# A change to a kernel

A Trainium2 kernel in raw Bass. Each change is traced through the code before it is run; then its result is given, and at the end why.

## The inputs

From the reference program:

~~~python
D_MODEL = 1024
BATCH = 1
SEQ = 1024
DEPTH = 1
ATTN_HEADS = 8
ATTN_HEAD_DIM = 64
ATTN_V_DIM = 2 * ATTN_HEAD_DIM
ROPE_THETA = 500000.0
ROPE_DIM = ATTN_HEAD_DIM // 4
Q_BLOCK = 128
GMLP_WIDTH = D_MODEL
GMLP_GROUPS = 8
GMLP_GROUP_DIM = GMLP_WIDTH // GMLP_GROUPS
GMLP_CHUNK = 128
PEER_HEADS = 8
PEER_KEYS = 128
PEER_EXPERTS = PEER_KEYS * PEER_KEYS
PEER_TOPK = 16
PEER_QDIM = 256
PEER_HALF = PEER_QDIM // 2
PEER_TOKEN_BLOCK = 128
NORM_EPS = 1e-6
N_MOD = 6
Q_COLS = ATTN_HEADS * 2 * ATTN_HEAD_DIM
K_COLS = ATTN_HEADS * 2 * ATTN_HEAD_DIM
V_COLS = ATTN_HEADS * ATTN_V_DIM
Z_COLS = 2 * GMLP_WIDTH
GATE_COLS = 2 * D_MODEL
IN_COLS = Q_COLS + K_COLS + V_COLS + Z_COLS + GATE_COLS
SPLITS = [Q_COLS, Q_COLS + K_COLS, Q_COLS + K_COLS + V_COLS, Q_COLS + K_COLS + V_COLS + Z_COLS]
kernel_name = "hybrid_diffattn_gmlp_peer_encoder"
~~~

The reference program's inputs, by name, type and shape:

~~~text
x: float32 [1, 1024, 1024]
c: float32 [1, 1024]
positions: int32 [1, 1024]
w_ada: float32 [1, 1024, 6144]
b_ada: float32 [1, 6144]
g_pre_mix: float32 [1, 1024]
g_post_mix: float32 [1, 1024]
w_in: float32 [1, 1024, 7168]
lambda_q1: float32 [1, 64]
lambda_k1: float32 [1, 64]
lambda_q2: float32 [1, 64]
lambda_k2: float32 [1, 64]
g_subln: float32 [1, 128]
w_attn_branch: float32 [1, 1024, 1024]
gmlp_ln_g: float32 [1, 1024]
gmlp_ln_b: float32 [1, 1024]
w_spatial: float32 [1, 8, 128, 128]
b_spatial: float32 [1, 8, 128]
w_gmlp_branch: float32 [1, 1024, 1024]
w_out: float32 [1, 1024, 1024]
g_pre_ffn: float32 [1, 1024]
g_post_ffn: float32 [1, 1024]
w_peer_q: float32 [1, 1024, 2048]
peer_sub_keys: float32 [1, 8, 2, 128, 128]
peer_u: float32 [1, 16384, 1024]
peer_v: float32 [1, 16384, 1024]
~~~

## The kernel

This version passes the check below. Parts that the changes do not touch are left out, as marked.

~~~python
import math
from contextlib import ExitStack
import numpy as np
import concourse.bass as bass
from concourse import mybir
F32 = mybir.dt.float32
F32R = mybir.dt.float32r
F16 = mybir.dt.float16
I32 = mybir.dt.int32
U32 = mybir.dt.uint32
ALU = mybir.AluOpType
ACT = mybir.ActivationFunctionType
AXX = mybir.AxisListType.X
P = 128
# ... lines 15 to 17 left out
TB = T // P
# ... lines 19 to 23 left out
KEYS = 128
# ... lines 25 to 32 left out
EARLY = 5 * TB
Q0, K0, V0, ZU0, ZV0, GA0, GG0 = 0, 8, 16, 24, 32, 40, 48
class Layer:
# ... lines 36 to 41 left out
    def sem(self, name):
        self.stage_sems.append(self.nc.alloc_semaphore(name=name))
        return self.stage_sems[-1]
# ... lines 45 to 51 left out
    def build(self):
        nc = self.nc
        with self.ctx:
# ... lines 55 to 63 left out
            self.psum = c.enter_context(nc.psum_tensor("psum", [P, 8, HALF], F32))
# ... lines 65 to 212 left out
    def mean_square(self, name, src, rstd, sq, total=None, summed_before=False):
        nc, ps = self.nc, self.psum
# ... lines 215 to 224 left out
        with ExitStack() as c:
# ... lines 226 to 229 left out
            with nc.Block() as block:
                @block.scalar
                def _(act):
# ... lines 233 to 240 left out
                    act.activation(rstd[:], ps[:, 2:4].rearrange("p b t -> p (b t)"), ACT.Copy).then_inc(copied, 1)
                @block.vector
                def _(dve):
# ... lines 244 to 250 left out
                    if summed_before:
                        parts = ps[:, 0, 0:KT * TB].rearrange("p (k b) -> p b k", b=TB)
# ... lines 253 to 255 left out
                    else:
                        dve.wait_ge(meaned, 1)
                        dve.tensor_scalar(token[:], ps[:, 0, 0:TB], EPS, None, ALU.add).then_inc(eps_added, 1)
# ... lines 259 to 263 left out
                def _(pe):
                    if make_total:
                        pe.wait_ge(summed, KT)
                    if not summed_before:
                        self.square_means(pe, ps[:, 0], total, self.ones_mean).then_inc(meaned, 1)
                    pe.wait_ge(on_diag, 1)
                    self.broadcast_rows(pe, [ps[:, 2], ps[:, 3]], diag).then_inc(spread, 1)
# ... lines 271 to 311 left out
    def projection(self, name, wt, first, x_hi, x_lo, tiles, act_out=None, dve_out=None, pe_after=None, dve_after=None, pool_program=None):
# ... lines 313 to 320 left out
        with ExitStack() as c:
# ... lines 322 to 325 left out
            with nc.Block() as block:
# ... lines 327 to 338 left out
                def _(act):
                    def split(j, s):
                        act.wait_ge(loaded[s], j * 8 + (16 - 8 * s))
                        act.wait_ge(product, j + 1)
                        act.activation(flat(w_hi, s), raw[:, s], ACT.Copy).then_inc(w_hi_done, 1)
# ... lines 344 to 347 left out
                    for s in range(2):
                        split(s, s)
                    if turns > 1:
                        with act.Fori(0, turns - 1) as it:
                            for s in range(2):
                                empty(it * 2 + s, s)
                                split(it * 2 + (2 + s), s)
# ... lines 355 to 357 left out
                def _(dve):
                    dve.sem_inc(w_split, 2)
                    def split(j, s):
                        dve.wait_ge(w_hi_done, j + 1)
                        dve.tensor_tensor(flat(w_lo, s), raw[:, s], flat(w_hi, s).bitcast(F32), ALU.subtract).then_inc(w_split, 1)
# ... lines 363 to 366 left out
                    for s in range(2):
                        split(s, s)
                    if dve_after is None:
                        with dve.Fori(0, turns - 1) as it:
                            for s in range(2):
                                empty(it * 2 + s, s)
                                split(it * 2 + (2 + s), s)
                        for s in range(2):
                            empty(tiles - 2 + s, s)
                    else:
                        empty(0, 0)
                        split(2, 0)
                        with dve.Fori(0, turns - 2) as it:
                            for s in range(2):
                                empty(it * 2 + (1 + s), 1 - s)
                                split(it * 2 + (3 + s), 1 - s)
                                dve_after(dve, it * 2 + s, s)
                        empty(tiles - 3, 1)
                        split(tiles - 1, 1)
# ... lines 386 to 392 left out
                def _(pe):
                    pe.sem_inc(product, 2)
                    pe.sem_inc(emptied, 2)
# ... lines 396 to 421 left out
    def attention(self, h_hi, h_lo):
        nc, w = self.nc, self.a["w_in"]
        ps = self.psum
        acc = [ps[:, 2 * s:2 * s + 2].rearrange("p b t -> p (b t)") for s in range(2)]
        turned = ps[:, 4:6].rearrange("p b t -> p (b t)")
        o_acc = ps[:, 6]
        job = ps[:, 7]
# ... lines 429 to 452 left out
        with ExitStack() as c:
# ... lines 454 to 495 left out
            with nc.Block() as block:
# ... lines 497 to 586 left out
                def _(dve):
                    dve.sem_inc(w_split, 2)
                    dve.sem_inc(x_split, 6)
                    dve.sem_inc(mixed, 2)
                    dve.sem_inc(a_split, 1)
# ... lines 592 to 679 left out
                def _(pe):
                    pe.sem_inc(projected, 4)
                    pe.sem_inc(exped, 2)
                    pe.sem_inc(a_turned, 2)
                    pe.sem_inc(out_summed, 1)
                    pe.sem_inc(out_copied, 1)
                    for half in range(2):
                        pe.sem_inc(stored[half], 16)
# ... lines 688 to 708 left out
                    def scores(h, b):
# ... lines 710 to 712 left out
                        for m in range(2):
                            own = map_rows[m]
                            pe.wait_ge(exped, h.at(2 * BPH, 2 * b + m + 1))
                            for half in range(2):
                                to = ps[:, 2 * m + half]
# ... lines 718 to 760 left out
    def to_scratch(self, name, first, tiles, func, dst, h_hi, h_lo, **others):
        stored = [self.sem(f"{name}_stored{i}") for i in range(2)]
        with ExitStack() as c:
# ... lines 764 to 769 left out
            with self.nc.Block() as block:
                @block.tensor
                def _(pe):
                    for s in range(2):
                        pe.sem_inc(stored[s], 16)
# ... lines 775 to 780 left out
    def gates(self, h_hi, h_lo):
# ... lines 782 to 789 left out
        with ExitStack() as c:
# ... lines 791 to 805 left out
            with nc.Block() as block:
# ... lines 807 to 814 left out
                def _(dve):
                    dve.sem_inc(multiplied, 2)
                    dve.sem_inc(dotted, 2)
# ... lines 818 to 830 left out
    def gmlp(self, h_hi, h_lo):
        nc, a, ps = self.nc, self.a, self.psum
        self.to_scratch("zu", ZU0, KT, ACT.Gelu_apprx_tanh, self.u_scr, h_hi, h_lo)
        with ExitStack() as c:
# ... lines 835 to 858 left out
            with nc.Block() as block:
                @block.tensor
                def _(pe):
                    for half in range(2):
                        last = pe.matmul(ps[:, half], self.ones_mean[:], total[:, half * HALF:(half + 1) * HALF], start=True, stop=True)
                    last.then_inc(mean_done, 1)
                @block.vector
                def _(dve):
                    dve.wait_ge(mean_done, 1)
                    for k in range(KT):
                        dve.tensor_tensor(zv[:, k], zv[:, k], ps[:, 0:2].rearrange("p b t -> p (b t)"), ALU.subtract).then_inc(centred, 1)
# ... lines 870 to 872 left out
    def spatial(self, zv, rstd, w, bias, tables):
        nc, a, ps = self.nc, self.a, self.psum
        G = KT
        turned = [ps[:, 2 * s:2 * s + 2].rearrange("p b t -> p (b t)") for s in range(2)]
        sv = [ps[:, 4 + 2 * s:6 + 2 * s].rearrange("p b t -> p (b t)") for s in range(2)]
# ... lines 878 to 892 left out
        with ExitStack() as c:
# ... lines 894 to 900 left out
            with nc.Block() as block:
# ... lines 902 to 942 left out
                def _(dve):
                    dve.sem_inc(gated, 2)
                    dve.sem_inc(biased, 2)
# ... lines 946 to 970 left out
                def _(pe):
                    pe.sem_inc(mixed, 2)
                    for s in range(2):
                        pe.sem_inc(stored[s], 16)
# ... lines 975 to 1007 left out
    def head_norm(self, o, hi, lo):
        nc, ps = self.nc, self.psum
# ... lines 1010 to 1020 left out
        with ExitStack() as c:
            sq = self.sb(c, "head_sq", [P, 2, T])
            token = self.sb(c, "head_token", [P, HEADS * TB])
            with nc.Block() as block:
# ... lines 1025 to 1041 left out
                def _(pe):
                    for h in range(HEADS):
                        pe.wait_ge(squared, h + 1)
                        self.square_means(pe, ps[:, 4], sq[:, h % 2], self.ones_head, h * TB).then_inc(meaned, 1)
                    for h in range(HEADS):
# ... lines 1047 to 1049 left out
                        self.broadcast_rows(pe, [ps[:, 2 * (h % 2)], ps[:, 2 * (h % 2) + 1]], sq[:, h % 2]).then_inc(spread, 1)
                @block.vector
                def _(dve):
# ... lines 1053 to 1057 left out
                    dve.tensor_scalar(token[:], ps[:, 4, 0:HEADS * TB], EPS, None, ALU.add).then_inc(eps_added, 1)
# ... lines 1059 to 1063 left out
                    for h in range(HEADS):
                        dve.wait_ge(spread, h + 1)
                        dve.scalar_tensor_tensor(o[:, h], o[:, h], self.subln_gain[:, 0:1],
                                                 ps[:, 2 * (h % 2):2 * (h % 2) + 2].rearrange("p b t -> p (b t)"),
# ... lines 1068 to 1081 left out
    def attention_branch(self, wide, x_hi, x_lo, sg_hi, sg_lo):
# ... lines 1083 to 1088 left out
        with ExitStack() as c:
# ... lines 1090 to 1099 left out
            def load_sg(pool, it, s):
                pool.wait_ge(sg_split, it * 2 + (s + 1))
                pool.sem_inc(held, 1)
                pool.dma_start(raw[:, s], self.sg_scr[bass.ds(it * 2 + s, 1)].rearrange("o p t -> (o p) t")).then_inc(sg_loaded[s], 16)
            with self.nc.Block() as block:
                @block.vector
                def _(dve):
                    dve.sem_inc(sg_split, 2)
# ... lines 1108 to 1130 left out
    def out_projection(self, wide, m_hi, m_lo, total):
        squared = self.sem("out_squared")
        summed = self.sem("out_summed")
        with ExitStack() as c:
# ... lines 1135 to 1143 left out
            with self.nc.Block() as block:
                @block.vector
                def _(dve):
                    dve.memset(total[:], 0.0).then_inc(summed, 1)
                    dve.sem_inc(summed, 1)
            self.projection("out", self.a["w_out"], 0, m_hi, m_lo, KT, act_out=act_out, dve_out=dve_out)
    def add_normed(self, name, y, coef, base_dram, x1, dst_dram, total=None, squares_too=False):
        nc, ps = self.nc, self.psum
# ... lines 1152 to 1157 left out
        with ExitStack() as c:
# ... lines 1159 to 1165 left out
            with nc.Block() as block:
# ... lines 1167 to 1183 left out
                if squares_too:
# ... lines 1185 to 1192 left out
                    def _(pe):
                        for k in range(KT):
                            pe.wait_ge(squared, k + 1)
                            self.square_means(pe, ps[:, 0], sq[:, k % 2], self.ones_mean, k * TB).then_inc(meaned, 1)
# ... lines 1197 to 1209 left out
    def side_tops(self, h2_hi, h2_lo, vals, idxs):
        nc, a, ps = self.nc, self.a, self.psum
# ... lines 1212 to 1220 left out
        with ExitStack() as c:
# ... lines 1222 to 1225 left out
                @block.sync
                def _(sp):
                    sp.dma_start(k_raw[:].rearrange("d s n -> d (s n)"), a["keysT"]).then_inc(keys_loaded, 16)
                @block.scalar
                def _(act):
                    act.wait_ge(keys_loaded, 16)
                    act.activation(k_hi[:], k_raw[:], ACT.Copy).then_inc(keys_hi_done, 1)
                @block.vector
                def _(dve):
                    dve.wait_ge(keys_hi_done, 1)
                    dve.tensor_tensor(k_lo[:], k_raw[:], k_hi[:].bitcast(F32), ALU.subtract).then_inc(keys_split, 1)
            q_hi = self.sb(c, "rq_hi_t", [P, 2, T], F32R)
            q_lo = self.sb(c, "rq_lo_t", [P, 2, T], F32R)
            work = self.sb(c, "rq_work", [P, TB, KEYS])
            top_v = self.sb(c, "rq_top_v", [P, TB, TOPK])
            top_i = self.sb(c, "rq_top_i", [P, TB, TOPK], U32)
            score = [ps[:, 4 + 2 * s:6 + 2 * s].rearrange("p b (c n) -> p (b c) n", n=KEYS) for s in range(2)]
            def act_out(act, j, s, acc, emptied):
                act.wait_ge(scored, j + 1)
                act.activation(q_hi[:, s], acc, ACT.Copy).then_inc(q_hi_done, 1)
            def dve_out(dve, j, s, acc, emptied):
                dve.wait_ge(q_hi_done, j + 1)
                dve.tensor_tensor(q_lo[:, s], acc, q_hi[:, s].bitcast(F32), ALU.subtract).then_inc(emptied, 1)
            def top(dve, j, s):
                n = [0]
                def all_so_far():
                    dve.wait_ge(tops, j * NTOPS + (n[0] + 2 * NTOPS))
                    dve.sem_inc(held, 1)
                def done(ins):
                    ins.then_inc(tops, 1)
                    n[0] += 1
                dve.wait_ge(scored, j + 3)
                all_so_far()
                for b in range(TB):
                    done(dve.max(top_v[:, b, 0:8], score[s][:, b]))
                all_so_far()
                for b in range(TB):
                    done(dve.match_replace(work[:, b], top_v[:, b, 0:8], score[s][:, b], LOWEST))
                for b in range(TB):
                    done(dve.max_index(top_i[:, b, 0:8], top_v[:, b, 0:8], score[s][:, b]))
                all_so_far()
                for b in range(TB):
                    done(dve.max(top_v[:, b, 8:16], work[:, b]))
                all_so_far()
                for b in range(TB):
                    done(dve.max_index(top_i[:, b, 8:16], top_v[:, b, 8:16], work[:, b]))
                all_so_far()
                done(dve.tensor_copy(vals[:, :, bass.ds(j, 1)].rearrange("p b o k -> p b (o k)"), top_v[:]))
                done(dve.tensor_copy(idxs[:, :, bass.ds(j, 1)].rearrange("p b o k -> p b (o k)"), top_i[:]))
                assert n[0] == NTOPS
            def pe_after(pe, j, s, emptied):
                pe.wait_ge(emptied, j + 3)
                pe.wait_ge(tops, j * NTOPS + NTOPS)
                kh = k_hi[:, bass.ds(j, 1)].rearrange("d o n -> d (o n)")
                kl = k_lo[:, bass.ds(j, 1)].rearrange("d o n -> d (o n)")
                for b in range(TB):
                    q = slice(b * P, (b + 1) * P)
                    pe.matmul(score[s][:, b], q_hi[:, s, q], kh, start=True, stop=False)
                    pe.matmul(score[s][:, b], q_hi[:, s, q], kl, start=False, stop=False)
                    last = pe.matmul(score[s][:, b], q_lo[:, s, q], kh, start=False, stop=True)
                last.then_inc(scored, 1)
            with nc.Block() as block:
                @block.vector
                def _(dve):
                    dve.sem_inc(tops, 2 * NTOPS)
                    dve.sem_inc(scored, 2)
            self.projection("rq", a["w_peer"], 0, h2_hi, h2_lo, SIDES, act_out=act_out, dve_out=dve_out,
                            pe_after=pe_after, dve_after=top)
    def scatter_weights(self, vals, idxs, h2_hi, h2_lo):
        nc, a, ps = self.nc, self.a, self.psum
        SEL = HEADS * TOPK
        GROUP, QUAD = 8, 4
        PIECES = 4
        GROUPS = P // GROUP
        QUADS = P // QUAD
        PER_BLOCK = EARLY // TB
        chain = self.sem("sc_chain")
        held = self.sem("sc_held")
        exp_in = self.sem("sc_exp_in")
        exp_out = self.sem("sc_exp_out")
# ... lines 1306 to 1311 stand in the diff
        iotas = self.sem("sc_iotas")
        u_loaded = self.sem("sc_u_loaded")
        u_hi_done = self.sem("sc_u_hi")
        u_split = self.sem("sc_u_split")
        hidden = self.sem("sc_hidden")
        gelu_done = self.sem("sc_gelu")
        h_stored = self.sem("sc_h_stored")
        hid = [ps[:, 2 * s:2 * s + 2].rearrange("p b t -> p (b t)") for s in range(2)]
        with ExitStack() as c:
            cand = self.sb(c, "sc_cand", [P, HEADS, TOPK, TOPK])
            cand2 = self.sb(c, "sc_cand2", [P, HEADS, TOPK * TOPK])
            best = self.sb(c, "sc_best", [P, HEADS, TOPK])
            pos = self.sb(c, "sc_pos", [P, HEADS, TOPK], U32)
            pos_i = self.sb(c, "sc_pos_i", [P, 2, SEL], U32)
            pos_h = self.sb(c, "sc_pos_h", [P, 2, SEL], F16)
            norm = self.sb(c, "sc_norm", [P, 2, HEADS])
            picks = self.sb(c, "sc_picks", [P, 3, SEL])
            scaled = self.sb(c, "sc_scaled", [SEL, P])
            key_pair = self.sb(c, "sc_key_pair", [SEL, 2, P])
            weight_h = self.sb(c, "sc_weight_h", [SEL, P], F16)
            parts = self.sb(c, "sc_weight_parts", [SEL, 2, P])
            iota16 = self.sb(c, "sc_iota16", [P, TOPK], F16)
            key_of = self.sb(c, "sc_key_of", [SEL, KEYS], F16)
            second = self.sb(c, "sc_second", [SEL, 2, GROUP, KEYS], F16)
            w_hi = self.sb(c, "sc_w_hi", [SEL, 2, GROUP, KEYS], F16)
            w_lo = self.sb(c, "sc_w_lo", [SEL, 2, GROUP, KEYS], F16)
            stage = self.sb(c, "sc_stage", [P, KEYS, P])
            u_raw = self.sb(c, "sc_u_raw", [P, D])
            u_hi = self.sb(c, "sc_u_hi_t", [P, 2, KT, P], F32R)
            u_lo = self.sb(c, "sc_u_lo_t", [P, 2, KT, P], F32R)
            gelu = self.sb(c, "sc_gelu_t", [P, T])
            flat = lambda w, s: w[:, s].rearrange("p k n -> p (k n)")
            with nc.Block() as block:
                @block.sync
                def _(sp):
                    dst = self.route_scr.rearrange("i j (b t) -> b j i t", t=P)
                    def load(at):
                        sp.dma_start(u_raw[:], a["peer_uT"][bass.ds(at, 1)].rearrange("o p n -> (o p) n")).then_inc(u_loaded, 16)
                    def blocks_loads(b):
                        snap = sp.snap if not isinstance(b, int) else (lambda value: value)
                        chunk = [snap(b * PER_BLOCK + i) for i in (4, 5, 6)]
                        free = [snap(b * PER_BLOCK + (i + 1)) for i in (4, 5, 6)]
                        for i in range(3):
                            sp.wait_ge(u_split, free[i])
                            load(chunk[i])
                    def store(at, piece):
                        k = slice(piece * KEYS // PIECES, (piece + 1) * KEYS // PIECES)
                        sp.dma_start(dst[bass.ds(at, 1), :, k].rearrange("o j i t -> (o j) i t"), stage[:, k]).then_inc(stored, 16)
                    load(0)
                    for j in range(1, 4):
                        sp.wait_ge(u_split, j + 1)
                        load(j)
                    with sp.Fori(0, TB - 1) as b:
                        at = sp.snap(b + 0)
                        blocks_loads(b)
                        ready = sp.snap(b * QUADS + (QUADS + 4))
                        next_chunk = [sp.snap(b * PER_BLOCK + i) for i in (7, 8)]
                        next_free = [sp.snap(b * PER_BLOCK + (i + 1)) for i in (7, 8)]
                        piece_stored = [sp.snap(b * 16 * PIECES + 16 * (i + 2)) for i in range(PIECES)]
                        sp.wait_ge(staged, ready)
                        store(at, 0)
                        sp.wait_ge(u_split, next_free[0])
                        load(next_chunk[0])
                        sp.wait_ge(stored, piece_stored[0])
                        store(at, 1)
                        sp.wait_ge(stored, piece_stored[1])
                        store(at, 2)
                        sp.wait_ge(u_split, next_free[1])
                        load(next_chunk[1])
                        sp.wait_ge(stored, piece_stored[2])
                        store(at, 3)
                    blocks_loads(TB - 1)
                    sp.wait_ge(staged, QUADS * TB + 4)
                    for piece in range(PIECES):
                        store(TB - 1, piece)
                    sp.wait_ge(stored, 16 * (PIECES * TB + 1))
                    sp.wait_ge(h_stored, 16 * (EARLY + 1))
                @block.gpsimd
                def _(pool):
                    pool.iota(iota16[:], [[1, TOPK]], base=0, channel_multiplier=0, allow_small_or_imprecise_dtypes=True).then_inc(iotas, 1)
                    pool.iota(key_of[:], [[1, KEYS]], base=0, channel_multiplier=0, allow_small_or_imprecise_dtypes=True).then_inc(iotas, 1)
                    pool.sem_inc(u_split, 1)
                    def split(j, s):
                        pool.wait_ge(u_hi_done, j + 1)
# ... lines 1396 to 1412 stand in the diff
                            n[0] += 1
                            ins.then_inc(chain, 1)
                        def all_so_far():
                            dve.wait_ge(chain, b * LINKS + (n[0] + 1))
                            dve.sem_inc(held, 1)
                        shape = [P, HEADS, TOPK, TOPK]
                        val = vals[:, bass.ds(b, 1)].rearrange("p o (h s) k -> p (o h) s k", s=2)
                        all_so_far()
                        do(dve.tensor_tensor(cand[:], val[:, :, 0].unsqueeze(3).to_broadcast(shape), val[:, :, 1].unsqueeze(2).to_broadcast(shape), ALU.add))
                        all_so_far()
                        cflat = [cand[:, h].rearrange("p a b -> p (a b)") for h in range(HEADS)]
                        for h in range(HEADS):
                            do(dve.max(best[:, h, 0:8], cflat[h]))
                        all_so_far()
                        for h in range(HEADS):
                            do(dve.match_replace(cand2[:, h], best[:, h, 0:8], cflat[h], LOWEST))
                        for h in range(HEADS):
                            do(dve.max_index(pos[:, h, 0:8], best[:, h, 0:8], cflat[h]))
                        all_so_far()
                        for h in range(HEADS):
                            do(dve.max(best[:, h, 8:16], cand2[:, h]))
                        all_so_far()
                        weight = picks[:, 2].rearrange("p (h k) -> p h k", k=TOPK)
                        dve.tensor_tensor(weight, best[:], best[:, :, 0:1].to_broadcast([P, HEADS, TOPK]), ALU.subtract).then_inc(exp_in, 1)
                        for h in range(HEADS):
                            do(dve.max_index(pos[:, h, 8:16], best[:, h, 8:16], cand2[:, h]))
                        all_so_far()
                        pflat = pos[:].rearrange("p h k -> p (h k)")
                        do(dve.tensor_single_scalar(pos_i[:, 0], pflat, 4, ALU.logical_shift_right))
                        do(dve.tensor_single_scalar(pos_i[:, 1], pflat, 15, ALU.bitwise_and))
                        all_so_far()
                        do(dve.tensor_copy(pos_h[:], pos_i[:]))
                        all_so_far()
                        half = lambda w: w.bitcast(F16)[:, 0:SEL * TOPK]
                        eq_flat = half(cand2[:].rearrange("p h c -> p (h c)"))
                        prod_flat = half(cand[:].rearrange("p h k a -> p (h k a)"))
                        eq = eq_flat.rearrange("p (k a) -> p k a", a=TOPK)
                        eq4 = eq_flat.rearrange("p (h k a) -> p h k a", h=HEADS, a=TOPK)
                        prod = prod_flat.rearrange("p (k a) -> p k a", a=TOPK)
                        prod4 = prod_flat.rearrange("p (h k a) -> p h k a", h=HEADS, a=TOPK)
                        idx = idxs[:, bass.ds(b, 1)].rearrange("p o (h s) k -> p (o h) s k", s=2)
                        for side in range(2):
                            do(dve.tensor_tensor(eq, pos_h[:, side].unsqueeze(2).to_broadcast([P, SEL, TOPK]),
                                                 iota16[:].unsqueeze(1).to_broadcast([P, SEL, TOPK]), ALU.is_equal))
                            all_so_far()
                            do(dve.tensor_tensor(prod4, eq4, idx[:, :, side].unsqueeze(2).to_broadcast(shape), ALU.mult))
                            all_so_far()
                            do(dve.tensor_reduce(picks[:, side], prod, AXX, ALU.add))
                        dve.wait_ge(exp_out, b + 1)
                        do(dve.tensor_reduce(norm[:, 0], weight, AXX, ALU.add))
                        all_so_far()
                        do(dve.reciprocal(norm[:, 1], norm[:, 0]))
# ... lines 1465 to 1471 stand in the diff
                        all_so_far()
                        do(dve.tensor_copy(parts[:, 0], weight_h[:]))
                        do(dve.tensor_tensor(parts[:, 1], scaled[:], weight_h[:], ALU.subtract))
                        all_so_far()
                        for q in range(GROUPS):
                            s = q % 2
# ... lines 1478 to 1485 stand in the diff
                        dve.wait_ge(onehots, b * GROUPS + (GROUPS + 2))
                        assert n[0] == LINKS, n[0]
                @block.scalar
                def _(act):
                    def split(j, s):
                        act.wait_ge(u_loaded, j * 16 + 16)
                        act.activation(flat(u_hi, s), u_raw[:], ACT.Copy).then_inc(u_hi_done, 1)
                    def chunk(j, s):
                        act.wait_ge(hidden, j + 1)
                        act.wait_ge(h_stored, j * 16 + 16)
                        act.activation(gelu[:], hid[s], ACT.Gelu_apprx_tanh).then_inc(gelu_done, 1)
                        act.wait_ge(gelu_done, j + 3)
                        act.dma_start(self.h_scr[bass.ds(j, 1)].rearrange("o p t -> (o p) t"), gelu[:]).then_inc(h_stored, 16)
                        split(j + 2, s)
                    split(0, 0)
                    split(1, 1)
                    weight = picks[:, 2]
                    def block_of_tokens(b, j, odd):
                        chunk(j, odd)
                        act.wait_ge(exp_in, b + 1)
                        act.activation(weight, weight, ACT.Exp).then_inc(exp_out, 1)
                        chunk(j + 1, 1 - odd)
                        chunk(j + 2, odd)
                        act.wait_ge(stored, b * (16 * PIECES) + 16)
                        for q in range(QUADS):
                            act.wait_ge(matrices, b * QUADS + (q + 5))
                            act.activation(stage[:, :, q * QUAD:(q + 1) * QUAD].rearrange("j i t -> j t i"),
                                           ps[:, 4 + q % 4].rearrange("j (t i) -> j t i", i=KEYS), ACT.Copy).then_inc(staged, 1)
                            if q == QUADS // 2:
                                chunk(j + 3, 1 - odd)
                        chunk(j + 4, odd)
                    with act.Fori(0, TB // 2) as two:
                        for odd in range(2):
                            block_of_tokens(two * 2 + odd, two * (2 * PER_BLOCK) + odd * PER_BLOCK, odd)
                @block.tensor
                def _(pe):
                    pe.sem_inc(matrices, 4)
                    pe.sem_inc(staged, 4)
                    pe.sem_inc(gelu_done, 2)
                    def up_piece(s, k, half):
                        t = slice(half * HALF, (half + 1) * HALF)
                        return self.product3(pe, ps[:, 2 * s + half], u_hi[:, s, k], u_lo[:, s, k], h2_hi[:, k, t], h2_lo[:, k, t],
                                             k == 0, k == KT - 1)
                    def up_ready(j):
                        pe.wait_ge(u_split, j + 2)
                        pe.wait_ge(gelu_done, j + 1)
                    def block_of_tokens(b, j, odd):
                        for i in range(3):
                            up_ready(j + i)
                            for half in range(2):
                                for k in range(KT):
                                    last = up_piece((odd + i) % 2, k, half)
                            last.then_inc(hidden, 1)
                        pe.wait_ge(chosen, b + 1)
                        pe.wait_ge(staged, b * QUADS + 4)
                        for i in range(3):
                            last = pe.transpose(ps[:, 4, i * P:(i + 1) * P], picks[:, i], self.ident[:])
                        last.then_inc(turned, 1)
                        for q in range(GROUPS):
                            i, at = divmod(q, GROUPS // 2)
                            if at == 0:
                                up_ready(j + (3 + i))
                            for piece in (2 * at, 2 * at + 1):
                                last = up_piece((odd + 3 + i) % 2, piece % KT, piece // KT)
# ... lines 1550 to 1555 stand in the diff
                                pe.wait_ge(staged, b * QUADS + (quad + 1))
                                for t in range(QUAD):
                                    to = ps[:, 4 + quad % 4, t * KEYS:(t + 1) * KEYS]
                                    tok = half * QUAD + t
                                    pe.matmul(to, second[:, s, tok], w_hi[:, s, tok], start=True, stop=False)
                                    last = pe.matmul(to, second[:, s, tok], w_lo[:, s, tok], start=False, stop=True)
                                last.then_inc(matrices, 1)
                    with pe.Fori(0, TB // 2) as two:
                        for odd in range(2):
                            block_of_tokens(two * 2 + odd, two * (2 * PER_BLOCK) + odd * PER_BLOCK, odd)
    def experts(self, h2_hi, h2_lo, y):
        nc, a, ps = self.nc, self.a, self.psum
        C = KEYS
        E = EARLY
        u_loaded = [self.sem(f"ex_u_loaded{i}") for i in range(2)]
        v_loaded = [self.sem(f"ex_v_loaded{i}") for i in range(2)]
        g_loaded = [self.sem(f"ex_g_loaded{i}") for i in range(2)]
        u_hi_done = self.sem("ex_u_hi")
        u_split = self.sem("ex_u_split")
        v_hi_done = self.sem("ex_v_hi")
        v_split = self.sem("ex_v_split")
        hidden = self.sem("ex_hidden")
        gelu_done = self.sem("ex_gelu")
        weighted = self.sem("ex_weighted")
        a_hi_done = self.sem("ex_a_hi")
        a_split = self.sem("ex_a_split")
        summed = self.sem("ex_summed")
        added = self.sem("ex_added")
        zeroed = self.sem("ex_zeroed")
        TILES = 2 * KT
        hid = [ps[:, 2 * s:2 * s + 2].rearrange("p b t -> p (b t)") for s in range(2)]
        with ExitStack() as c:
            u_raw = self.sb(c, "u_raw", [P, 2, D])
            u_hi = self.sb(c, "u_hi", [P, 2, KT, P], F32R)
            u_lo = self.sb(c, "u_lo", [P, 2, KT, P], F32R)
            v_raw = self.sb(c, "v_raw", [P, 2, D])
            v_hi = self.sb(c, "v_hi", [P, 4, D], F32R)
            v_lo = self.sb(c, "v_lo", [P, 4, D], F32R)
            g = self.sb(c, "g", [P, 2, T])
            act_hi = self.sb(c, "act_hi", [P, 4, T], F32R)
            act_lo = self.sb(c, "act_lo", [P, 4, T], F32R)
            flat = lambda w, s: w[:, s].rearrange("p k n -> p (k n)")
            def arrivals(j, s):
                return j * 8 + (16 - 8 * s)
            with nc.Block() as block:
                @block.sync
                def _(sp):
                    def fetch(src, at, to, arrived):
                        sp.dma_start(to, src[bass.ds(at, 1)].rearrange("o p n -> (o p) n")).then_inc(arrived, 16)
                    with sp.Fori(0, E // 2) as it:
                        at = [sp.snap(it * 2 + s) for s in range(2)]
                        free = [sp.snap(it * 2 + (s + 1)) for s in range(2)]
                        for s in range(2):
                            sp.wait_ge(a_split, free[s])
                            fetch(self.route_scr, at[s], g[:, s], g_loaded[s])
                            fetch(self.h_scr, at[s], u_raw[:, s], u_loaded[s])
                            sp.wait_ge(v_split, free[s])
                            fetch(a["peer_v"], at[s], v_raw[:, s], v_loaded[s])
                    for s in range(2):
                        sp.wait_ge(a_split, E + s + 1)
                        fetch(a["peer_uT"], E + s, u_raw[:, s], u_loaded[s])
                        fetch(self.route_scr, E + s, g[:, s], g_loaded[s])
                        sp.wait_ge(v_split, E + s + 1)
                        fetch(a["peer_v"], E + s, v_raw[:, s], v_loaded[s])
                    with sp.Fori(E // 2 + 1, C // 2) as it:
                        at = [sp.snap(it * 2 + s) for s in range(2)]
                        free = [sp.snap(it * 2 + (s + 1)) for s in range(2)]
                        u_free = [sp.snap(it * 2 + (s + 1 - E)) for s in range(2)]
                        for s in range(2):
                            sp.wait_ge(u_split, u_free[s])
                            fetch(a["peer_uT"], at[s], u_raw[:, s], u_loaded[s])
                            sp.wait_ge(a_split, free[s])
                            fetch(self.route_scr, at[s], g[:, s], g_loaded[s])
                            sp.wait_ge(v_split, free[s])
                            fetch(a["peer_v"], at[s], v_raw[:, s], v_loaded[s])
                @block.scalar
                def _(act):
                    def split_u(j, s):
                        act.wait_ge(u_loaded[s], arrivals(j, s))
                        act.activation(flat(u_hi, s), u_raw[:, s], ACT.Copy).then_inc(u_hi_done, 1)
# ... lines 1636 to 1664 left out
                def _(dve):
                    dve.memset(y[:], 0.0).then_inc(zeroed, 1)
                    dve.sem_inc(u_split, 2)
                    dve.sem_inc(v_split, 2)
                    dve.sem_inc(weighted, 2)
                    dve.sem_inc(a_split, 2)
# ... lines 1671 to 1696 left out
                    def add(pair, tiles=range(TILES)):
                        for n in tiles:
# ... lines 1699 to 1701 left out
                            dve.tensor_tensor(to, to, ps[:, 4 + n % 4], ALU.add).then_inc(added, 1)
# ... lines 1703 to 1730 left out
                def _(pe):
                    pe.sem_inc(added, 4)
                    def up(j, ring):
# ... lines 1734 to 1736 left out
                        for half in range(2):
                            t = slice(half * HALF, (half + 1) * HALF)
                            for k in range(KT):
                                last = self.product3(pe, ps[:, 2 * s + half], u_hi[:, s, k], u_lo[:, s, k],
                                                     h2_hi[:, k, t], h2_lo[:, k, t], k == 0, k == KT - 1)
                        last.then_inc(hidden, 1)
                    def down(pair, rings):
                        pe.wait_ge(a_split, pair * 2 + 4)
                        pe.wait_ge(v_split, pair * 2 + 4)
                        for n in range(TILES):
# ... lines 1747 to 1750 left out
                            for r in rings:
                                last = self.product3(pe, ps[:, 4 + n % 4], v_hi[:, r, d], v_lo[:, r, d],
# ... lines 1753 to 1821 left out
~~~

## The check

Each version is built for the chip and then run in the instruction-level simulator with its race detector on. The run must end, and the outputs must be finite and agree with the reference within bounds. A version can fail by a data race, a semaphore race, a deadlock, NaN or inf, wrong values, a read of memory that it has not written, or a refusal by the build. The simulator fills memory that was never written with NaN and refuses most reads of bytes that still belong to an earlier tile.

## Change 1, to the kernel above

~~~diff
--- before.py
+++ after.py
@@ -1306,6 +1306,9 @@
         chosen = self.sem("sc_chosen")
         turned = self.sem("sc_turned")
         onehots = self.sem("sc_onehots")
+        keys_ready = self.sem("sc_keys_ready")
+        seconds = self.sem("sc_seconds")
+        pool_held = self.sem("sc_pool_held")
         matrices = self.sem("sc_matrices")
         staged = self.sem("sc_staged")
         stored = self.sem("sc_stored")
@@ -1396,17 +1399,37 @@
                         pool.tensor_tensor(flat(u_lo, s), u_raw[:], flat(u_hi, s).bitcast(F32), ALU.subtract).then_inc(u_split, 1)
                     split(0, 0)
                     split(1, 1)
+                    def second_hots(b, groups):
+                        for q in groups:
+                            s = q % 2
+                            pool.wait_ge(matrices, b * QUADS + (2 * q + 2))
+                            pool.sem_inc(pool_held, 1)
+                            for g in range(GROUP):
+                                t = q * GROUP + g
+                                made = pool.tensor_scalar(second[:, s, g], key_of[:], key_pair[:, 1, t:t + 1], None, ALU.is_equal)
+                            made.then_inc(seconds, 1)
+                    pool.wait_ge(iotas, 2)
+                    pool.sem_inc(pool_held, 1)
                     with pool.Fori(0, TB // 2) as two:
-                        for i in range(2 * PER_BLOCK):
-                            split(two * (2 * PER_BLOCK) + (i + 2), i % 2)
+                        for odd in range(2):
+                            b, j = two * 2 + odd, two * (2 * PER_BLOCK) + (odd * PER_BLOCK + 2)
+                            for i in range(3):
+                                split(j + i, (odd * PER_BLOCK + i) % 2)
+                            pool.wait_ge(keys_ready, b + 1)
+                            pool.sem_inc(pool_held, 1)
+                            second_hots(b, range(0, 3 * GROUPS // 4))
+                            split(j + 3, (odd * PER_BLOCK + 3) % 2)
+                            second_hots(b, range(3 * GROUPS // 4, GROUPS))
+                            split(j + 4, (odd * PER_BLOCK + 4) % 2)
                 @block.vector
                 def _(dve):
                     dve.sem_inc(stored, 16)
                     dve.sem_inc(h_stored, 16)
                     dve.sem_inc(chain, 1)
                     dve.sem_inc(onehots, 2)
+                    dve.sem_inc(seconds, 1)
                     dve.wait_ge(iotas, 2)
-                    LINKS = 57
+                    LINKS = 56
                     with dve.Fori(0, TB) as b:
                         n = [0]
                         def do(ins):
@@ -1465,7 +1488,9 @@
                         all_so_far()
                         dve.tensor_tensor(weight, weight, norm[:, 1].unsqueeze(2).to_broadcast([P, HEADS, TOPK]), ALU.mult).then_inc(chosen, 1)
                         dve.wait_ge(turned, b + 1)
-                        do(dve.tensor_copy(key_pair[:].rearrange("k a t -> k (a t)"), ps[:, 4, 0:2 * P]))
+                        dve.wait_ge(seconds, b * GROUPS + 1)
+                        dve.tensor_copy(key_pair[:].rearrange("k a t -> k (a t)"), ps[:, 4, 0:2 * P]).then_inc(keys_ready, 1)
+                        dve.wait_ge(keys_ready, b + 1)
                         do(dve.tensor_scalar(scaled[:], ps[:, 4, 2 * P:3 * P], WEIGHT_SCALE, None, ALU.mult))
                         all_so_far()
                         do(dve.tensor_copy(weight_h[:], scaled[:]))
@@ -1478,8 +1503,7 @@
                             dve.wait_ge(matrices, b * QUADS + (2 * q + 2))
                             for g in range(GROUP):
                                 t = q * GROUP + g
-                                at_first, at_second = key_pair[:, 0, t:t + 1], key_pair[:, 1, t:t + 1]
-                                dve.tensor_scalar(second[:, s, g], key_of[:], at_second, None, ALU.is_equal)
+                                at_first = key_pair[:, 0, t:t + 1]
                                 dve.tensor_scalar(w_hi[:, s, g], key_of[:], at_first, parts[:, 0, t:t + 1], ALU.is_equal, ALU.mult)
                                 made = dve.tensor_scalar(w_lo[:, s, g], key_of[:], at_first, parts[:, 1, t:t + 1], ALU.is_equal, ALU.mult)
                             made.then_inc(onehots, 1)
@@ -1550,6 +1574,7 @@
                             if at == GROUPS // 2 - 1:
                                 last.then_inc(hidden, 1)
                             pe.wait_ge(onehots, b * GROUPS + (q + 3))
+                            pe.wait_ge(seconds, b * GROUPS + (q + 2))
                             s = q % 2
                             for half in range(2):
                                 quad = 2 * q + half
~~~

### Trace

1. Hunks in order.
 - Three semaphores are added: `keys_ready`, `seconds`, `pool_held`.
 - The GpSimd program gains `second_hots`, which writes `second` from `key_of` and `key_pair[:, 1]`. Its split loop is unrolled per token block, with parity `(odd * PER_BLOCK + i) % 2`.
 - The VectorE prologue adds `dve.sem_inc(seconds, 1)`, and `LINKS` goes from 57 to 56.
 - The `key_pair` copy now waits on `seconds`, increments `keys_ready` in place of `chain`, and is followed by a self-wait.
 - VectorE loses the `second` write.
 - TensorE gains a wait on `seconds`.
 - Sizes: TB = 8, GROUPS = 16, QUADS = 32, PER_BLOCK = 5.

2. Does `assert n[0] == LINKS` still hold? The `do` calls are: cand 1; five passes over 8 heads 40 (41); shift and mask 2 (43); `pos_h` 1 (44); two sides of 3 (50); norm sum 1 (51); reciprocal 1 (52); then, in the old code, key_pair, scaled, weight_h and two parts, giving 57. Removing key_pair gives 56. `chain` starts at 1 and each wait is `b * LINKS + (n[0] + 1)`, so block 1 starts at 57 = 1 + 56. The count closes.

3. Do the split indices and slots match the old ones? Old: `split(two*10 + i + 2, i % 2)`. New, odd = 0: j = 2, 3, 4, then 5, then 6, with slots 0, 1, 0, 1, 0. New, odd = 1: j = 7, 8, 9, 10, 11 with slots 1, 0, 1, 0, 1. The last block (b = 7) ends at split(41), as before, and the SP loads number 4 + 35 + 3 = 42. These agree.

4. Who orders the GpSimd reads of `key_pair` after its write? The copy carries `.then_inc(keys_ready, 1)`. GpSimd runs `pool.wait_ge(keys_ready, b + 1)` and then a `pool_held` increment before any `tensor_scalar`. Only VectorE increments `keys_ready`, once per block, so value b + 1 means exactly copy b. `key_of` is covered by `pool.wait_ge(iotas, 2)`. That wait is there, and the Trainium skill's GPSIMD reference warns that consecutive Pool instructions are no barrier between the Q7 cores.

5. May VectorE overwrite `key_pair` while GpSimd still reads it? `seconds` starts at 1 and gains 16 a block. The copy in block b waits `b * GROUPS + 1`: 1 at b = 0 (its own prologue increment), 17 at b = 1, 113 at b = 7. Each is reached only once all 16 groups of the earlier block are signalled. VectorE's own `key_pair[:, 0]` reads are covered by the closing wait `onehots, b * GROUPS + (GROUPS + 2)`. No write-after-read gap remains.

6. One signal serves eight GpSimd instructions: `made.then_inc(seconds, 1)` sits on the last only. Can it fire before an earlier one lands? That page says an instruction completes when every core has its write drained, and a core starts instruction N+1 only after its share of N. All eight cores finishing the eighth therefore implies that each finished its share of the first seven. No two of the eight touch the same output bytes.

7. Does TensorE read `second` after the right group? It waits `b * GROUPS + (q + 2)`: at b = 0, q = 0, 2 = prologue 1 + group 0; at b = 3, q = 8, 58 = 1 + 48 + 9; at b = 7, q = 15, 129 = 1 + 128. In the other direction, GpSimd waits `matrices, b * QUADS + (2 * q + 2)`. With 4 initial, q = 2 at b = 0 needs 6, which is both quads of group 0, the previous user of slot 0. At q = 15 it needs 32, which is through group 13. The slot is free each time.

8. Can the mixed increments of `seconds` meet a wait wrongly? VectorE's increment precedes its first `keys_ready`, and GpSimd increments only after that. TensorE's first wait, 2, therefore needs both in that order, and later ones come from GpSimd alone. No semaphore race follows.

9. PSUM bank 4: TensorE transposes `picks` into it, VectorE copies and scales from it, and TensorE then writes quad 0 there. The copy is finished at `dve.wait_ge(keys_ready, b + 1)`, and the scaled read at the following `all_so_far`. Both precede onehot group 0, which TensorE awaits with `onehots, b * GROUPS + (q + 3)`. GpSimd touches no PSUM: `key_pair`, `key_of` and `second` come from `self.sb`.

10. Deadlock: GpSimd now stalls between splits. Before the stall in block b it has split through 5b+4. TensorE needs splits 5b to 5b+2 before the transposes, and 5b+3, 5b+4 at q = 0 and q = 8. All are available. Reaching split(5b+4) needs ScalarE's `chunk(j + 2)`, which needs hidden 5b+3 and load(5b+4); that load waits only for split(5b+3). ScalarE's exponential waits on VectorE's `exp_in`, which comes before the transposes. None of these needs `keys_ready` of the same block.

11. After 12 groups GpSimd does split(5b+5), needing `u_hi_done` 5b+6, from ScalarE's `chunk(j + 3)` at quad 16. Quad 16 belongs to group 8, so seconds 0 to 8 suffice, and hidden 5b+4 comes at q = 7. The load of 5b+5 needs split(5b+4), already done. Group 11 needs matrices 32b+24, which is quads through 19. Quad 19 needs staged 32b+20, that is quads 0 to 15. ScalarE reaches that before its chunk. This closes.

12. Split(5b+6) needs load(5b+6), which SP issues after split(5b+5), and ScalarE's last chunk, after hidden 5b+5 at q = 15, incremented before that group's waits. SP's loads 5b+7 and 5b+8 wait for splits 5b+6 and 5b+7. The latter is GpSimd's first split of the next block, needing only ScalarE's `chunk(j)` there, before its `stored` wait. SP can therefore finish storing block b, and ScalarE's `stored` wait in block b+1 is met. In the last block, load(41) waits `u_split` 42, which is split(40), done after group 11. No cycle appears.

13. Legality: `pool.tensor_scalar` takes fp16 `key_of`, a [P, 1] scalar from `key_pair` and fp16 output, all in SBUF over 128 partitions, with `t` at most 127. It is the instruction VectorE issued, moved. The Trainium skill does not say whether `is_equal` is refused on GpSimd for these dtypes, and the default dtype in `self.sb` is left out. GpSimd already runs `tensor_tensor` on SBUF here. Keys 0 to 127 are exact in fp16, so the one-hot values are unchanged.

14. Weighing: data, slots, counts and cyclic waits all close. The riskiest new access is GpSimd's read of `key_pair` against the next block's copy, closed by `dve.wait_ge(seconds, b * GROUPS + 1)`. The residual doubt is the build's acceptance of the moved instruction. The forecast is a pass.

Verdict before the run: it passes the check (chance of passing: 88 in 100).

### Result

The version passed the check. It also gave the right result on a Trainium2 chip.

## Why change 1 passed

A near version deadlocked:

~~~text
DeadlockException: Deadlock detected!
simulate(): machine quiescent with 19 timeline(s) still parked — deadlock:
  core 0 I-10014: parked on SemWait { wait: SyncWait { sync_type: semaphore, id: 108, ant_name: Some("sc_seconds"), wait_mode: sem_ge_reg, wait_value: None, wait_reg: Some("PE_tmp_9973") }, receive_overhead_ns: 12 }
  core 0 I-13783: parked on SemWait { wait: SyncWait { sync_type: semaphore, id: 115, ant_name: Some("sc_u_split"), wait_mode: sem_ge_reg, wait_value: None, wait_reg: Some("SP_tmp_8094") }, receive_overhead_ns: 0 }
[cut]
~~~

From that version to this one:

~~~diff
--- before.py
+++ after.py
@@ -1309,4 +1309,5 @@
         keys_ready = self.sem("sc_keys_ready")
         seconds = self.sem("sc_seconds")
+        pool_held = self.sem("sc_pool_held")
         matrices = self.sem("sc_matrices")
         staged = self.sem("sc_staged")
@@ -1403,4 +1404,5 @@
                             s = q % 2
                             pool.wait_ge(matrices, b * QUADS + (2 * q + 2))
+                            pool.sem_inc(pool_held, 1)
                             for g in range(GROUP):
                                 t = q * GROUP + g
@@ -1408,4 +1410,5 @@
                             made.then_inc(seconds, 1)
                     pool.wait_ge(iotas, 2)
+                    pool.sem_inc(pool_held, 1)
                     with pool.Fori(0, TB // 2) as two:
                         for odd in range(2):
@@ -1414,7 +1417,8 @@
                                 split(j + i, (odd * PER_BLOCK + i) % 2)
                             pool.wait_ge(keys_ready, b + 1)
-                            second_hots(b, range(0, GROUPS // 2))
+                            pool.sem_inc(pool_held, 1)
+                            second_hots(b, range(0, 3 * GROUPS // 4))
                             split(j + 3, (odd * PER_BLOCK + 3) % 2)
-                            second_hots(b, range(GROUPS // 2, GROUPS))
+                            second_hots(b, range(3 * GROUPS // 4, GROUPS))
                             split(j + 4, (odd * PER_BLOCK + 4) % 2)
                 @block.vector
~~~

The change could most easily have broken in a wait cycle across GpSimd, ScalarE and TensorE, and `second_hots(b, range(0, 3 * GROUPS // 4))` prevents it.

GpSimd's `split(j + 3, ...)` is split 5b+5 and needs `u_hi_done` 5b+6. ScalarE supplies that in `chunk(j + 3, 1 - odd)`, placed after quad 16 (`q == QUADS // 2`). Quad 16 belongs to group 8, which TensorE starts only at `seconds` 16b+10, so one-hot groups 0 to 8 must exist. The passing version makes 0 to 11 first.

The near version made only 0 to 7 (`range(0, GROUPS // 2)`), so `seconds` stopped at 16b+9. In block 0 TensorE waits for 10, ScalarE for quad 16 and GpSimd for split 5's high part. The message names a `PE_tmp` wait on `sc_seconds` and an `SP_tmp` wait on `sc_u_split`. The latter fits SP's load 6, which needs split 5. The two printed waits hold their values in registers, and the other 17 parked timelines are cut, so the values and the block come from the code, not from the message.

The rule is in-order waiting, and it comes from the code. The `pool_held` increments also differ, but nothing printed ties them to this deadlock; their separate effect is not run.

The trace in hindsight. Step 11 decided it: "Quad 16 belongs to group 8, so seconds 0 to 8 suffice" is the edge the near version breaks, since its groups ended at 7. Step 12 closes the remaining loads. 

Step 13 rested partly on the left-out default dtype in `self.sb` and left open whether `is_equal` is accepted in a GpSimd `tensor_scalar`. The build's acceptance and the correct chip result settle that for these operands. Step 14 ranked the `key_pair` overwrite above this cycle as the riskiest place; the near version's fault lay in the cycle.

To carry over. When work moves onto an in-order engine that also feeds a pipeline, find, for each wait placed between its pieces, which piece the awaited engine must first consume, and check that this piece comes before the wait.
